# A change to a kernel

A Trainium2 kernel in raw Bass. Each change is traced through the code before it is run; then its result is given, and at the end why.

## The inputs

From the reference program:

~~~python
D_MODEL = 1024
BATCH = 1
SEQ = 1024
DEPTH = 1
HEAD_DIM = 64
NSA_HEADS = 8
NSA_KV_GROUPS = 2
CMP_BLOCK = 32
CMP_STRIDE = 16
CMP_HIDDEN = 256
SLC_BLOCK = 64
SLC_TOPK = 16
WINDOW = 512
FOX_HEADS = 4
DIFF_HEADS = 4
DIFF_QK_DIM = HEAD_DIM // 2
N_GROUPS = 4
EXPERTS_PER_GROUP = 8
N_EXPERTS = N_GROUPS * EXPERTS_PER_GROUP
TOPK_IN_GROUP = 2
D_EXPERT = 256
Q_BLOCK = 128
SLC_Q_BLOCK = 64
RMS_EPS = 1e-6
NEG_INF = -1e30
FORCE_SCORE = 1e4
NSA_Q = NSA_HEADS * HEAD_DIM
NSA_KV = NSA_KV_GROUPS * HEAD_DIM
NSA_GATE = NSA_HEADS * 3
FOX_W = FOX_HEADS * HEAD_DIM
DIFF_W = DIFF_HEADS * HEAD_DIM
MIX_WIDTH = NSA_Q + FOX_W + DIFF_W
IN_WIDTHS = (NSA_Q, NSA_KV, NSA_KV, NSA_KV, NSA_KV, NSA_KV, NSA_KV, NSA_GATE,
             FOX_W, FOX_W, FOX_W, FOX_HEADS, DIFF_W, DIFF_W, DIFF_W)
D_IN = sum(IN_WIDTHS)
kernel_name = "hybrid_nsa_fox_diff_hmoe"
_drawn_inputs = setup_inputs
def setup_inputs(seed: int = 0) -> dict:
    key = jax.random.key(seed)
    ks = jax.random.split(key, 24)
    L, D = DEPTH, D_MODEL
    def nrm(k, shape, fan_in):
        return jax.random.normal(k, shape, jnp.float32) * fan_in ** -0.5
    def small(k, shape, s):
        return s * jax.random.normal(k, shape, jnp.float32)
    return {
        'x': jax.random.normal(ks[0], (BATCH, SEQ, D), jnp.float32),
        'norm_attn': 1.0 + small(ks[1], (L, D), 0.02),
        'w_in': nrm(ks[2], (L, D, D_IN), D),
        'b_gate': small(ks[3], (L, NSA_GATE), 0.02),
        'b_fgt': 2.0 + 2.0 * jax.random.uniform(ks[4], (L, FOX_HEADS), jnp.float32),
        'cmp_k_pe': small(ks[5], (L, CMP_BLOCK, HEAD_DIM), 0.1),
        'cmp_k_w1': nrm(ks[6], (L, CMP_BLOCK * HEAD_DIM, CMP_HIDDEN), CMP_BLOCK * HEAD_DIM),
        'cmp_k_w2': nrm(ks[7], (L, CMP_HIDDEN, HEAD_DIM), CMP_HIDDEN),
        'cmp_v_pe': small(ks[8], (L, CMP_BLOCK, HEAD_DIM), 0.1),
        'cmp_v_w1': nrm(ks[9], (L, CMP_BLOCK * HEAD_DIM, CMP_HIDDEN), CMP_BLOCK * HEAD_DIM),
        'cmp_v_w2': nrm(ks[10], (L, CMP_HIDDEN, HEAD_DIM), CMP_HIDDEN),
        'diff_lambda': small(ks[11], (L, 4, DIFF_QK_DIM), 0.1),
        'diff_subln': 1.0 + small(ks[12], (L, HEAD_DIM), 0.02),
        'w_out': nrm(ks[13], (L, MIX_WIDTH, D), MIX_WIDTH),
        'norm_ffn': 1.0 + small(ks[14], (L, D), 0.02),
        'w_grp': nrm(ks[15], (L, D, N_GROUPS), D),
        'b_grp': small(ks[16], (L, N_GROUPS), 0.01),
        'w_exp': nrm(ks[17], (L, D, N_EXPERTS), D),
        'b_exp': small(ks[18], (L, N_EXPERTS), 0.01),
        'w_e_gate': nrm(ks[19], (L, N_EXPERTS, D, D_EXPERT), D),
        'w_e_up': nrm(ks[20], (L, N_EXPERTS, D, D_EXPERT), D),
        'w_e_down': nrm(ks[21], (L, N_EXPERTS, D_EXPERT, D), D_EXPERT),
        'norm_final': 1.0 + small(ks[22], (D,), 0.02),
    }
def setup_inputs(seed=0):
    import zlib
    import numpy as np
    out = dict(_drawn_inputs(seed))
    spreads = {}
    factors = {'b_gate': 26.283,
     'cmp_k_pe': 25.965,
     'diff_subln': 3.643,
     'b_grp': 19.354,
     'b_exp': 11.136,
     'norm_final': 7.982,
     'b_fgt': 3.186,
     'cmp_v_pe': 3.623,
     'norm_ffn': 3.685}
    for name, (base, spread) in spreads.items():
        noise = np.random.default_rng([zlib.crc32(name.encode()), seed]).standard_normal(out[name].shape)
        drawn = base * np.exp(spread * noise) if base else spread * noise
        out[name] = jnp.asarray(drawn.astype(out[name].dtype))
    for name, factor in factors.items():
        out[name] = (out[name] * factor).astype(out[name].dtype)
    return out
~~~

## The kernel

This version passes the check below. Parts that the changes do not touch are left out, as marked.

~~~python
import numpy as np
import concourse.bass as bass
from concourse import mybir
from contextlib import ExitStack
SEQ, D = 1024, 1024
P = 128
NT = SEQ // P
KC = D // P
HD = 64
VW = HD + 1
NSA_H, FOX_H, DIFF_H = 8, 4, 4
NCMP = 63
EPS = 1e-6
NEG, FLOOR = -1e30, -1e28
LAM_INIT = 0.8 - 0.6
NE, DE = 32, 256
CAP = 96
MAX_OVF = 2 * SEQ // (CAP + 1)
SURE = 2
NB = NE + SURE
RING = 5
EARLY = 8
HOST = (16, 24)
ORDER = [NE // 4 * (n % 4) + n // 4 for n in range(NE)]
TILE = (*ORDER[:HOST[0]], NE, *ORDER[HOST[0]:HOST[1]], NE + 1, *ORDER[HOST[1]:])
LABEL = [ORDER[h - 1] for h in HOST]
LOAD = [n - sum(n >= h + k for k, h in enumerate(HOST)) for n in range(NB)]
# ... lines 28 to 33 stand in the diff
OCOLS = SURE + MAX_OVF + (SURE + MAX_OVF) % 2
ROUT = 36
NGL = 28
WN = (384, 412)
GELU = 2 * (2 / np.pi) ** 0.5
# ... lines 39 to 41 left out
_CW = [("ident", P), ("scale", 16), ("eps", 1), ("dist", SEQ), ("distw", 640), ("distc", 512), ("tri", P), ("tris", P),
       ("fi4", 4), ("fi32", 32), ("tok", 8), ("thr", NTHR), ("ecap", 32), ("jj", MAX_OVF),
       ("e31", 32), ("iota", CAP), ("rows", CAP), ("ocol", OCOLS), ("cvalid", 8), ("slopes", 12), ("kb", 96), ("cb", 16), ("qpos", 8), ("fie", 32)]
# ... lines 45 to 50 left out
class Unit:
    def __init__(self, kind, head, u=0):
# ... lines 53 to 59 left out
        for t in range(NT):
            for c, k in enumerate(range(lo(t), t + 1, 4)):
# ... lines 62 to 67 left out
    def masked(self, k):
        c, j, t0, nt = self.s[k]
# ... lines 70 to 74 left out
class Plan:
    LEAD, DEEP = 6, 1
    def __init__(self):
# ... lines 78 to 86 left out
        for n, x in enumerate(self.units):
# ... lines 88 to 93 left out
            for k, (c, *_) in enumerate(x.s):
# ... lines 95 to 99 left out
        for f, x in enumerate(self.full):
# ... lines 101 to 125 left out
        self.bank, self.before, last = {}, {}, {}
# ... lines 127 to 161 left out
def program(nc, a, out):
# ... lines 163 to 167 left out
    with ctx:
# ... lines 169 to 192 left out
        ssq = small("ssq", [P, 40])
        rstd, nv, nz = (small(n, [P, 40]) for n in ("rstd", "nv", "nz"))
# ... lines 195 to 212 left out
        ZC, ZD, ZE = ZB + 64 * KB, ZB + 89 * KB, ZB + 153 * KB
# ... lines 214 to 299 left out
        YO = at("YO", [P, 2, D], f32, ZD + 56 * KB)
# ... lines 301 to 323 left out
        wrow, wdc = late("wrow", [P, NTILES + 1]), late("wdc", [P, 1])
        whl = late("whl", [P, 2, 2, NT], f32r)
        junk3 = at("junk3", [P, D], f32, ZB + 60 * KB)
        PS = ctx.enter_context(nc.psum_tensor("PS", [P, 8, 512], f32))
# ... lines 328 to 333 left out
        def sem(n):
            return ctx.enter_context(nc.semaphore(n))
# ... lines 336 to 340 left out
        rs_guess = sem("rs_guess")
        rs_mid = sem("rs_mid")
        rs_done = sem("rs_done")
# ... lines 344 to 404 left out
        h_ev = sem("h_ev")
        h_mm = sem("h_mm")
# ... lines 407 to 413 stand in the diff
        m_x1 = sem("m_x1")
        m_gu = sem("m_gu")
# ... lines 416 to 420 left out
        m_dn = sem("m_dn")
        m_y0 = sem("m_y0")
        m_y1 = sem("m_y1")
# ... lines 424 to 433 left out
        k_ss = sem("k_ss")
# ... lines 435 to 440 left out
        M_BANK, O_BANK = PLAN.bank, (6, 7)
        RS_D, RS_H, RS_K = 4, 5, 13
# ... lines 443 to 449 stand in the diff
            def of(self, name):
                return self.names.index(name) + 1
# ... lines 452 to 461 left out
        DV = Events(dve_did, ["sub", "gl", "gc", "nz", "az", "u", "dm", "rd", "er", "g1", "g24", "gcv", "le", "mn", "lf"]
# ... lines 463 to 467 left out
                    + ["gs", "md", "ids", "gsum", "den0", "den", "w1", "w2", "whi", "wlo", "oh_w00", "oh_w01", "oh_w10", "oh_w11",
                       "vz", "cntb", "cmp", "v", "sc", "sca", "top0", "host0", "scb", "sc1", "top1", "host1",
                       "pf0", "f0", "pf1", "f1", "d1", "c1", "c1a", "there", "d2", "c2", "c2b", "place_e", "w_hi", "wrow",
# ... lines 471 to 479 left out
        PEV = Events(pe_did, ["cum", "hk", "trk", "hv", "fx0", "ok", "trv", "fx1", "fx2", "ov", "fx3", "fx4", "fx5",
                              "fx6", "fx7", "rank_a", "rank_b", "idt", "cnt", "wrow", "ido"])
# ... lines 482 to 487 left out
        def _(sp_):
# ... lines 489 to 513 left out
            def load_z(kv, g):
                for part, z in enumerate((zh, zl)):
# ... lines 516 to 537 left out
            def load_unit(x):
                if x.kind == "D":
                    q0, k0 = (HD * x.head + g * P + 32 * x.u for g in (G_QD, G_KD))
                    for b, (qp, kp_) in enumerate(((0, 0), (1, 0), (0, 1))):
# ... lines 542 to 581 left out
            for f, x in enumerate(PLAN.full):
# ... lines 583 to 608 left out
            def load_up(q, e):
                return sp_.dma_start(wgu[q][:].rearrange("p (c k) n -> p c (k n)", k=2),
                                     a["wgu"][e].rearrange("c p n -> p c n"))
# ... lines 612 to 619 stand in the diff
            sp_.wait_ge(dq_done, 8)
            sp_.dma_start(wr[:], a["wr"].rearrange("p (k n) -> p k n", k=KC)).then_inc(router_in, 16)
            sp_.dma_start(gf[:], a["g_ffn"]).then_inc(router_in, 16)
            load_expert(TILE[0], 0)
# ... lines 624 to 629 left out
            for t in range(NT):
                p = t % 2
                if t + 2 < NT:
                    sp_.wait_ge(g_tr, 2 * t + 2)
                    sp_.dma_start(ot[:, p, :], O_d[(t + 2) * P:(t + 3) * P, :]).then_inc(o_in[p], 16)
                    sp_.wait_ge(x2_done, 2 * t + 2)
# ... lines 636 to 662 stand in the diff
            with sp_.Fori(0, MAX_OVF) as j:
                with sp_.If(j < n_ovf):
                    eid = sp_.value_load(info[0:1, bass.ds(j + 1, 1)], min_val=0, max_val=NE - 1)
                    sp_.wait_ge(m_dn, NB)
                    sp_.wait_ge(ovf_y, j + 1)
                    load_up(0, eid).then_inc(ovf_w, 16)
                    load_down(0, eid).then_inc(ovf_w, 16)
            for p in range(2):
                sp_.wait_ge(y_st[p], 16 * NB // 2)
# ... lines 672 to 679 left out
        def _(pool):
# ... lines 681 to 683 left out
            def newton(col, w, n, count):
                y, v, z = (b[:, col:col + w] for b in (rstd, nv, nz))
                def did(ins, k):
                    ins.then_inc(rs_mid, 1)
                    pool.wait_ge(rs_mid, 4 * count + k)
                    apart(pool)
                did(nc.gpsimd.tensor_scalar(out=v, in0=ssq[:, col:col + w], scalar1=1.0 / n, scalar2=EPS,
                                            op0=ALU.mult, op1=ALU.add), 1)
                pool.wait_ge(rs_guess, count + 1)
                apart(pool)
                did(nc.gpsimd.tensor_tensor(out=z, in0=y, in1=y, op=ALU.mult), 2)
                did(nc.gpsimd.tensor_tensor(out=z, in0=z, in1=v, op=ALU.mult), 3)
                did(nc.gpsimd.tensor_scalar(out=z, in0=z, scalar1=-0.5, scalar2=1.5, op0=ALU.mult,
                                            op1=ALU.add), 4)
                nc.gpsimd.tensor_tensor(out=y, in0=y, in1=z, op=ALU.mult).then_inc(rs_done, 1)
            for b, (t, w) in enumerate(A_BATCH):
                pool.wait_ge(ss_done, t + w)
                newton(t, w, D, b)
# ... lines 702 to 787 left out
            newton(8, 32, HD, RS_D)
            for t in range(NT):
                pool.wait_ge(h_ss, t + 1)
                newton(2 + t, 1, D, RS_H + t)
# ... lines 792 to 795 left out
            def gather(n):
                p = n % 2
                col = TILE[n]
                pool.wait_ge(m_tr, n + 1)
                if n == EARLY:
                    pool.wait_ge(dve_did, DV.of("idp"))
                if TILE[n] == NE:
                    pool.wait_ge(dve_did, DV.of("ids_ov"))
                pool.indirect_dma_start(
                    out=XG[0:CAP, p, :], out_offset=None, in_=h2_d,
                    in_offset=bass.IndirectOffsetOnAxis(ap=ids[0:CAP, col:col + 1], axis=0),
                    bounds_check=SEQ - 1, oob_is_err=False).then_inc(xg_in[p], 16)
            def scatter(n):
                p = n % 2
# ... lines 810 to 816 stand in the diff
                    in_=YO[0:CAP, p, :], in_offset=None, bounds_check=SEQ - 1, oob_is_err=False,
                    compute_op=ALU.add).then_inc(y_st[p], 16)
            for n in range(NB):
# ... lines 820 to 825 left out
            for n in range(NB - 4, NB):
                scatter(n)
            for p in range(2):
                pool.wait_ge(y_st[p], 16 * NB // 2)
            n_ovf = pool.value_load(info[0:1, 0:1], min_val=0, max_val=MAX_OVF)
            with pool.Fori(0, MAX_OVF) as j:
                with pool.If(j < n_ovf):
                    pool.wait_ge(ovf_y, j + 1)
                    nc.gpsimd.tensor_copy(out=idc[0:CAP, 0:1], in_=ids[0:CAP, bass.ds(j + NB, 1)]).then_inc(ovf_pool, 1)
                    nc.gpsimd.tensor_copy(out=wdc[0:CAP, 0:1], in_=wrow[0:CAP, bass.ds(j + NB, 1)])                      .then_inc(ovf_pool, 1)
# ... lines 836 to 844 left out
                    pool.indirect_dma_start(
                        out=x2_d, out_offset=bass.IndirectOffsetOnAxis(ap=idc[0:CAP, 0:1], axis=0),
                        in_=YO[0:CAP, 0, :], in_offset=None, bounds_check=SEQ - 1, oob_is_err=False,
# ... lines 848 to 853 stand in the diff
                return nc.scalar.activation(o, i, ACT.Identity, **kw)
            def inv_sqrt(col, w, n, count):
                y = rstd[:, col:col + w]
                nc.scalar.activation(y, ssq[:, col:col + w], ACT.Ln, scale=1.0 / n, bias=C("eps")).then_inc(rs_ln, 1)
                act.wait_ge(rs_ln, count + 1)
                nc.scalar.activation(y, y, ACT.Exp, scale=-0.5).then_inc(rs_guess, 1)
            def split_hi(n, halves=1):
                act.wait_ge(wn_in, 16 * (n + 1))
                w = KC * WN[n] // halves
                for h in range(halves):
                    copy(wnh[:, h * w:(h + 1) * w], wn[:, h * w:(h + 1) * w]).then_inc(wn_hi, 1)
# ... lines 865 to 870 left out
            def squares(b):
                t0, w = A_BATCH[b]
                for t in range(t0, t0 + w):
# ... lines 874 to 876 left out
                    nc.scalar.activation(junk[:], xt[:, t, :], ACT.Square, accum_out=ssq[:, t:t + 1])\
                      .then_inc(ss_done, 1)
                act.wait_ge(ss_done, t0 + w)
                inv_sqrt(t0, w, D, b)
            def a_high(t):
                for c in range(2):
                    act.wait_ge(a_tr, 2 * t + c + 1)
                    copy(hTh[:, 4 * c:4 * c + 4, ts(t, P)],
                         PS[:, 2 * (t % 2) + c, :].rearrange("p (k t) -> p k t", k=4)).then_inc(a_hi, 1)
            def project_copy(h, t):
                act.wait_ge(c_mm, NT * h + t + 1)
                b = 4 + t % 4
                ins = copy(V[:, 6 * h:6 * h + 6, t, 0:HD],
                           PS[:, b, 0:384].rearrange("p (h d) -> p h d", h=6))
                if h:
                    ins = copy(GL[:, t, :], PS[:, b, 384:412])
                ins.then_inc(c_free, 1)
            def w_hi(g, p, k):
                act.wait_ge(w_in[p], k)
                copy(wth[:, p, :], wst[:, p, :]).then_inc(b_whi, 1)
            def t_hi(g, p, j):
                act.wait_ge(t_st[p], 32 * j + 1)
                for h in range(2):
                    act.wait_ge(b_mm, 2 * g + (h + 1))
                    apart(act)
                    nc.scalar.activation(thi[:, p, h * 512:(h + 1) * 512], PS[:, 2 * p + h, :], ACT.Identity,
                                         scale=cst[:, bass.ds(g + COL["scale"][0], 1)]).then_inc(b_hi, 1)
# ... lines 904 to 927 left out
            AC.did("eg", nc.scalar.activation(G24[:].rearrange("p c t -> p t c"), GL[:, :, 0:24], ACT.Exp,
                                              scale=-1.0))
            act.wait_ge(dve_did, DV.of("az"))
            AC.did("ef", nc.scalar.activation(tmpd[:, :, 4:8], tmpd[:, :, 0:4], ACT.Exp, scale=-1.0))
# ... lines 932 to 971 left out
            def exps(x, k):
                c, j, t0, nt = x.s[k]
# ... lines 974 to 979 left out
                if x.kind == "C":
                    ins = nc.scalar.activation(pt[0:HD, (n + 2) % 6, :], PS[0:HD, n % 3, :], ACT.Exp,
                                               scale=C("slopes", x.head, x.head + 1)[0:HD],
# ... lines 983 to 986 left out
                else:
                    h = x.head + (NSA_H if x.kind == "D" else 0)
                    w = 8 * h + j - 4 * c + 4
                    ins = nc.scalar.activation(pt[:, (n + 2) % 6, 0:nt * P], PS[:, n % 3, 0:nt * P], ACT.Exp,
                                               scale=C("slopes", h, h + 1), bias=C("kb", w, w + 1))
                ins.then_inc(p_ready, 1)
            def wo_high(r):
                act.wait_ge(wo_in, 16 * 4)
                copy(woh[:, r, :], wraw[:, r, :]).then_inc(wo_hi, 1)
            for slot_ in SLOTS:
                for x, k in PLAN.s_at.get(slot_, ()):
                    exps(x, k)
                if slot_ == 1:
                    act.wait_ge(b_free, 4 + 32)
                    copy(identr[:], ident)
                    copy(trimr[:], C("tris"), scale=NEG).then_inc(trim_set, 1)
                if 0 <= slot_ - PLAN.diff0 - 2 < 16 and (slot_ - PLAN.diff0) % 2 == 0:
                    wo_high((slot_ - PLAN.diff0 - 2) // 2)
            def o_high(t, p, halves=(0, 1)):
                for c in halves:
                    act.wait_ge(g_tr, 2 * t + (c + 1))
                    copy(oth[:, p, 4 * c:4 * c + 4, :].rearrange("p k t -> p (k t)"), PS[:, c, :]).then_inc(g_hi, 1)
# ... lines 1009 to 1013 left out
            AC.did("trisr", copy(trisr[:], C("tris")))
            AC.did("onesr", copy(onesr[:], ones[:]))
            def sumsq(t):
                act.wait_ge(x2_done, 2 * t + 2)
                nc.scalar.activation(junk2[:], x2[:, t % 2, :], ACT.Square, accum_out=ssq[:, 2 + t:3 + t])\
# ... lines 1019 to 1021 left out
            def hT_copy(t):
                for c in range(2):
                    act.wait_ge(h_tr, 2 * t + c + 1)
                    copy(h2T[:, 4 * c:4 * c + 4, :].rearrange("p k t -> p (k t)"), PS[:, 4 + c, :]).then_inc(h_ev, 1)
# ... lines 1026 to 1035 left out
            def x_copy(p):
                return copy(XT[:, p, 0:4, :].rearrange("p k t -> p (k t)"), PS[:, 0, 0:4 * CAP])
            def m_x(n):
                act.wait_ge(m_tr, n + 3)
                x_copy(n % 2).then_inc(m_x0, 1)
            def m_exp(n):
                act.wait_ge(m_cl, n + 1)
                nc.scalar.activation(ge[:], ge[:], ACT.Exp, scale=-1.0).then_inc(m_e, 1)
            def m_out(n):
                p = n % 2
                act.wait_ge(m_dn, n + 1)
                if n >= 2:
                    act.wait_ge(y_st[p], 16 * (n // 2))
                col = TILE[n]
                if n == 0:
                    act.wait_ge(dve_did, DV.of("wrow"))
                if n == EARLY:
# ... lines 1053 to 1063 stand in the diff
                    for p in range(2):
                        act.wait_ge(x2_st[p], 16 * NT // 2)
                    act.wait_ge(h_xg, 2 * NT)
                else:
                    act.wait_ge(pe_did, PEV.of("wrow"))
                for c in range(2):
                    copy(wdh[l % 2][:, c, :], wdn[SLOT[l]][:, c, :]).then_inc(m_whi, 1)
            m_x(0)
            m_split_hi(0)
            for n in range(NB):
                m_exp(n)
                if n + 1 < NB:
                    m_x(n + 1)
                if n:
                    m_out(n - 1)
                if n + 1 < NB and LOAD[n + 1] != LOAD[n]:
                    m_split_hi(LOAD[n + 1])
            m_out(NB - 1)
            n_ovf = act.value_load(info[0:1, 0:1], min_val=0, max_val=MAX_OVF)
            with act.Fori(0, MAX_OVF) as j:
                with act.If(j < n_ovf):
                    act.wait_ge(y_st[0], 16 * NB // 2)
# ... lines 1086 to 1088 left out
                    for c in range(2):
                        copy(wdh[0][:, c, :], wdn[0][:, c, :]).then_inc(ovf_act, 1)
                    act.wait_ge(ovf_dve, 11 * j + 2)
                    nc.scalar.activation(ge[:], ge[:], ACT.Exp, scale=-1.0).then_inc(ovf_act, 1)
                    act.wait_ge(ovf_pe, 3 * j + 3)
                    copy(YO[0:CAP, 0, 0:512], PS[0:CAP, 5, :], scale=wdc[0:CAP, 0:1]).then_inc(ovf_act, 1)
            for b, (t0, w) in enumerate(K_BATCH):
                for t in range(t0, t0 + w):
                    act.wait_ge(k_in[t], 16)
                    if t:
                        act.wait_ge(k_ss, t)
                    nc.scalar.activation(junk3[:], xf[:, t, :], ACT.Square, accum_out=ssq[:, t:t + 1])\
                      .then_inc(k_ss, 1)
                act.wait_ge(k_ss, t0 + w)
                inv_sqrt(t0, w, D, RS_K + b)
        @block.vector
        def _(dve):
            V_ = nc.vector
            lk = Count()
            def chain(ins):
                v = lk.next()
                ins.then_inc(link, 1)
                dve.wait_ge(link, v)
            dve.sem_inc(a_free, 4)
            dve.sem_inc(b_free, 4)
            dve.sem_inc(m_y0, 1)
            dve.sem_inc(m_y1, 1)
            dve.wait_ge(gbc_in, 16)
            def normal(t):
                dve.wait_ge(rs_done, 1 + sum(t >= x for x, _ in A_BATCH[1:]))
                if t >= 2:
                    dve.wait_ge(a_tr, 2 * t - 2)
                V_.scalar_tensor_tensor(out=xn[:, t % 2, :], in0=xt[:, t, :], scalar=rstd[:, t:t + 1],
# ... lines 1122 to 1168 left out
            D_("nz", V_.tensor_scalar(out=td(0), in0=z, scalar1=-1.0, scalar2=None, op0=ALU.mult))
# ... lines 1170 to 1393 left out
            dve.wait_ge(rs_done, RS_D + 1)
# ... lines 1395 to 1403 left out
            def normalise(t):
                dve.wait_ge(rs_done, RS_H + t + 1)
# ... lines 1406 to 1408 left out
            def logits(t):
                dve.wait_ge(rs_done, RS_H + t + 1)
# ... lines 1411 to 1448 left out
            def lists(t0, t1, tag):
                ts_, n = slice(t0, t1), t1 - t0
                for k in range(2):
                    tt(f"tok{k}{tag}", oh_tok[:, k, ts_], onehot[:, k, ts_], bc(C("tok", t0, t1), NE), ALU.mult)
# ... lines 1453 to 1519 left out
            fi32, col = C("fi32"), [slice(c, c + 1) for c in LABEL]
            src = 5 % 2
            inc = vt[:, src, 16:]
# ... lines 1523 to 1529 stand in the diff
                D1("host0", host0, sc, ALU.is_equal, top)
                D1("scb", sc[:, col[1]], sc[:, col[1]], ALU.add, 0.75)
                STT("sc1", sc, host0, -1000.0, sc, ALU.mult, ALU.add)
                red("top1", top, sc, ALU.max)
                D1("host1", host1, sc, ALU.is_equal, top)
                tt("pf0", pf, host0, fi32, ALU.mult)
# ... lines 1536 to 1541 stand in the diff
                D1("there", pf, con1, ALU.is_equal, f1)
                STT("d2", dv_, con1, con1[:, col[1]], pf, ALU.subtract, ALU.mult)
                tt("c2", con2, con1, dv_, ALU.subtract)
                D_("c2b", V_.tensor_copy(out=con2[:, col[1]], in_=f1))
                D_("place_e", V_.tensor_scalar(out=place_e[0:1, :], in0=con2[0:1, :], scalar1=-1.0, scalar2=float(NE),
                                               op0=ALU.mult, op1=ALU.add))
            def first_weights():
                dve.wait_ge(pe_did, PEV.of("wrow"))
                D_("w_hi", V_.tensor_copy(out=wrow[0:CAP, 0:NE], in_=PS[0:CAP, 4, 64:64 + NE]))
                tt("wrow", wrow[0:CAP, 0:NE], wrow[0:CAP, 0:NE], PS[0:CAP, 4, 64 + NE:64 + 2 * NE], ALU.add)
            def count_rest():
# ... lines 1553 to 1556 left out
                for i, k in enumerate((1, 2, 4, 8, 16)):
# ... lines 1558 to 1570 left out
            def swap_weights():
                tt("w_by", picked[0:CAP], moved[0:CAP], over_e(wrow[0:CAP, 0:NE]), ALU.mult)
                red("w_at", by_group(pf[0:CAP])[:, :, 0:6], picked[0:CAP], ALU.add)
                D_("wrp", V_.tensor_copy(out=late_(wrow[0:CAP, 0:NE]), in_=by_group(pf[0:CAP])[:, :, 0:6]))
# ... lines 1575 to 1602 left out
            def tile_columns(k):
                eq = in_tile[:, :, :, 0, :]
                for h, tag in enumerate(("in_whi", "in_wlo")):
# ... lines 1606 to 1619 left out
            def overflow_ids():
# ... lines 1621 to 1623 left out
                D_("wo_hi", V_.tensor_copy(out=wrow[0:CAP, NE:NTILES], in_=po[:, 1]))
                tt("wrow_ov", wrow[0:CAP, NE:NTILES], wrow[0:CAP, NE:NTILES], po[:, 2], ALU.add)
            def x_copy(p):
                return V_.tensor_copy(out=XT[:, p, 4:8, :].rearrange("p k t -> p (k t)"), in_=PS[:, 1, 0:4 * CAP])
            def m_x(n):
                dve.wait_ge(m_tr, n + 3)
                x_copy(n % 2).then_inc(m_x1, 1)
            def halves(p):
                return PS[:, 2 + p, 0:2 * CAP], PS[:, 2 + p, 2 * CAP:4 * CAP]
            def m_gate(n):
                gate, up = halves(n % 2)
                dve.wait_ge(m_gu, n + 1)
                V_.tensor_scalar(out=ge[:], in0=gate, scalar1=MIN_ARG, scalar2=None, op0=ALU.max).then_inc(m_cl, 1)
                if n < NB - 1:
                    m_x(n + 1)
                dve.wait_ge(m_e, n + 1)
                chain(V_.tensor_scalar(out=gd[:], in0=ge[:], scalar1=1.0, scalar2=None, op0=ALU.add))
                chain(V_.reciprocal(out=gd[:], in_=gd[:]))
                chain(V_.tensor_tensor(out=gd[:], in0=gd[:], in1=gate, op=ALU.mult))
                hi, lo = (x[:, n % 2].rearrange("p c t -> p (c t)") for x in (aTh, aTl))
                chain(V_.tensor_tensor(out=gd[:], in0=gd[:], in1=up, op=ALU.mult))
                chain(V_.tensor_copy(out=hi, in_=gd[:]))
                V_.tensor_tensor(out=lo, in0=gd[:], in1=hi.bitcast(f32), op=ALU.subtract).then_inc(m_act, 1)
            def m_split_lo(l):
                for c in range(2):
                    dve.wait_ge(m_whi, 2 * l + c + 1)
                    V_.tensor_tensor(out=wdl[SLOT[l]][:, c, :], in0=wdn[SLOT[l]][:, c, :],
                                     in1=wdh[l % 2][:, c, :].bitcast(f32), op=ALU.subtract).then_inc(m_wlo, 1)
            def m_out(n):
                p = n % 2
                dve.wait_ge(m_dn, n + 1)
# ... lines 1655 to 1664 stand in the diff
            for n in range(NB):
                m_gate(n)
                if n + 1 < NB and LOAD[n + 1] != LOAD[n]:
                    m_split_lo(LOAD[n + 1])
# ... lines 1669 to 1690 left out
            m_out(NB - 1)
            n_ovf = dve.value_load(info[0:1, 0:1], min_val=0, max_val=MAX_OVF)
            with dve.Fori(0, MAX_OVF) as j:
                with dve.If(j < n_ovf):
                    dve.wait_ge(y_st[0], 16 * NB // 2)
# ... lines 1696 to 1715 left out
                        V_.tensor_tensor(out=wdl[0][:, c, :], in0=wdn[0][:, c, :], in1=wdh[0][:, c, :].bitcast(f32),
                                         op=ALU.subtract).then_inc(ovf_dve, 1)
                    dve.wait_ge(ovf_pe, 3 * j + 3)
# ... lines 1719 to 1740 stand in the diff
        @block.tensor
        def _(pe_):
            mm, tp = nc.tensor.matmul, nc.tensor.transpose
# ... lines 1744 to 1752 left out
            def project(h, t):
# ... lines 1754 to 1760 left out
                for x, w in ((hTh, 0), (hTl, 0), (hTh, 1)):
                    if t == 0 and w == 1:
                        pe_.wait_ge(wn_split, 2 + h)
                    for k in range(KC):
                        ins = mm(o, x[:, k, t * P:(t + 1) * P], wv[w][:, k, :],
                                 start=(k == 0 and x is hTh and w == 0), stop=(k == KC - 1 and w == 1))
                ins.then_inc(c_mm, 1)
            def pair_of_groups(j, between=None):
                for p in range(2):
                    pe_.wait_ge(b_split, 2 * j + (p + 1))
                    for h in range(2):
                        pe_.wait_ge(b_free, 4 * j + (2 * p + h + 1))
                        for k in range(KC):
                            for w, x in ((wth, hTh), (wth, hTl), (wtl, hTh)):
                                ins = mm(PS[:, 2 * p + h, :], w[:, p, k * P:(k + 1) * P],
# ... lines 1776 to 1791 left out
            def prefix(o, tri, src, before, w):
                mm(o[:, 0:NT * w], C(tri), src, start=True, stop=False)
                return mm(o[:, 0:NT * w], ones[:], before, start=False, stop=True)
# ... lines 1795 to 1799 left out
            def hidden(kv, n):
                pe_.wait_ge(dve_did, DV.of("b1" + n))
                for c in range(16):
                    ins = mm(PS[:, 4, 0:256], blk[:, c, :], w1[:, kv, c, :], start=(c == 0), stop=(c == 15))
# ... lines 1804 to 1809 left out
            def spread(*ns):
                for n in ns:
# ... lines 1812 to 1816 left out
                    PEV.did(f"fx{n}", mm(PS[:, (7, 5)[n % 2], :], ones[:], dg[:, n % 4], start=True, stop=True))
# ... lines 1818 to 1886 left out
            def scores(x, k):
                c, j, t0, nt = x.s[k]
# ... lines 1889 to 1915 left out
            def values(x, k):
                c, j, t0, nt = x.s[k]
# ... lines 1918 to 1992 left out
            def count_tokens(t0, t1, tag):
# ... lines 1994 to 1996 left out
                for t in range(t0, t1):
                    n = NT - 1 - t
                    if n:
                        mm(rank[:, (t + 1) * NE:], onesr[:], memb[:, t, :].unsqueeze(1).broadcast_to([P, n, NE]),
                           start=(t == 0), stop=False, skip_group_check=True)
                ins = mm(rank[:, t0 * NE:t1 * NE], trisr[:], memb[:, t0:t1].rearrange("p t e -> p (t e)"),
                         start=False, stop=(t1 == NT), skip_group_check=True)
                if t0:
                    PEV.did("rank_b" if t1 == NT else "rank_a", ins)
            def project(t, h, ks):
                for k in ks:
                    for x, w in ((oth, woh), (oth, wol), (otl, woh)):
                        ins = mm(PS[:, 2 + h, :], x[:, t % 2, k, :], w[:, k, h * 512:(h + 1) * 512],
# ... lines 2010 to 2036 left out
            def token_lists(t0, t1, tag):
                for k in range(2):
                    pe_.wait_ge(dve_did, DV.of(f"in_row{k}{tag}"))
                    for t in range(t0, t1):
                        ins = mm(PS[0:CAP, 4, 0:NE], in_row[:, k, t, :], oh_tok[:, k, t, :],
# ... lines 2042 to 2046 left out
            for t in range(NT):
                ins = mm(PS[:, 6, 0:NE], onesr[:], memb[:, t, :], start=(t == 0), stop=(t == NT - 1))
            PEV.did("cnt", ins)
            for k in range(2):
                pe_.wait_ge(dve_did, DV.of(f"oh_w{k}1"))
                for t in range(NT):
                    ins = mm(PS[0:CAP, 4, 64:64 + 2 * NE], in_row[:, k, t, :],
                             oh_w[:, k, t].rearrange("p h e -> p (h e)"),
                             start=(k == 0 and t == 0), stop=(k == 1 and t == NT - 1))
            PEV.did("wrow", ins)
            def overflow_ids():
                pe_.wait_ge(dve_did, DV.of("wrow"))
                for k in range(2):
                    pe_.wait_ge(dve_did, DV.of(f"ov_row{k}"))
                    for t in range(NT):
                        ins = mm(PS[0:CAP, 4, 128:128 + 3 * OCOLS], in_row[:, k, t, :],
# ... lines 2063 to 2072 left out
            def up_product(p, q):
                for c in range(KC):
                    for f in range(4):
                        for h in range(2):
                            lo = f * P + h * HD
                            ins = mm(PS[h * HD:(h + 1) * HD, 2 + p, f * CAP:(f + 1) * CAP],
# ... lines 2079 to 2091 stand in the diff
                pe_.wait_ge(xg_in[n % 2], 16 * (n // 2 + 1))
                x_transposes(n % 2).then_inc(m_tr, 1)
            def m_up(n):
# ... lines 2095 to 2108 stand in the diff
                if n + 1 < NB:
                    m_transposes(n + 1)
                if n == 11:
# ... lines 2112 to 2114 left out
            m_down(NB - 1)
            pe_.wait_ge(m_y0, NB + 1)
            pe_.wait_ge(m_y1, NB + 1)
            n_ovf = pe_.value_load(info[0:1, 0:1], min_val=0, max_val=MAX_OVF)
            with pe_.Fori(0, MAX_OVF) as j:
                with pe_.If(j < n_ovf):
# ... lines 2121 to 2127 left out
                    down_product(0, 0).then_inc(ovf_pe, 1)
# ... lines 2129 to 2132 left out
def constants():
    c = np.zeros((P, CONSTS), np.float32)
    p = np.arange(P)[:, None]
    def put(name, v):
        s, e = COL[name]
        c[:, s:e] = np.broadcast_to(np.asarray(v, np.float32).reshape(-1, e - s) if np.ndim(v) else v, (P, e - s))
    put("ident", np.eye(P))
    d = p - np.arange(SEQ)[None] + (SEQ - P)
    put("dist", np.where(d >= 0, -d, NEG))
    d = p - np.arange(640)[None] + 512
    put("distw", np.where((d >= 0) & (d < 512), -d, NEG))
    d = (p[:, :, None] + P * np.arange(NT)[None, :, None]) - (16 * np.arange(64)[None, None] + 31)
    put("distc", np.where(d >= 0, -d, FLOOR).reshape(P, 512))
    m = np.arange(P)[None]
    put("tri", p <= m)
    put("tris", p < m)
    sc = np.ones((P, 16))
# ... lines 2150 to 2154 left out
    c[:, COL["scale"][0]:COL["scale"][1]] = sc
    put("slopes", [slope(h, NSA_H) for h in range(NSA_H)] + [slope(h, DIFF_H) for h in range(DIFF_H)])
    all_slopes = np.array([slope(h, NSA_H) for h in range(NSA_H)] + [slope(h, DIFF_H) for h in range(DIFF_H)])
    put("kb", (all_slopes[None, :, None] * (p[:, :, None] + P * (np.arange(8) - 6)[None, None])).reshape(P, 96))
    put("cb", (all_slopes[None, :NSA_H, None] * (16 * p[:, :, None] + 31 - 256 - 512 * np.arange(2)[None, None]))
        .reshape(P, 16))
# ... lines 2161 to 2167 stand in the diff
    put("ocol", NE + np.arange(OCOLS))
    put("rows", rank - (CAP - 1) / 2)
    put("thr", CAP * np.arange(1, NTHR + 1))
    put("ecap", CAP * np.arange(NE) - (CAP - 1) / 2)
    put("jj", np.arange(MAX_OVF))
    put("e31", CAP * (NE - 1 - np.arange(NE)))
    put("eps", EPS)
    put("cvalid", (p + P * np.arange(8)[None]) >= 31)
    return c
def layout(i):
    w = i["w_in"][0]
    at, cols = 0, {}
    for n, k in zip(_NAMES, _WIDTHS):
        cols[n] = w[:, at:at + k]
        at += k
    t = np.concatenate([cols[n] for n in ("kc", "vc", "q", "fq", "ks", "kw", "fk", "dq", "dk")], 1)
    wt = t.reshape(KC, P, 16, P).transpose(2, 1, 0, 3).reshape(16, P, SEQ)
    n0 = np.concatenate([cols["vs"], cols["vw"], cols["fv"][:, :P]], 1)
    n1 = np.concatenate([cols["fv"][:, P:], cols["dv"], cols["gate"], cols["ff"]], 1)
    kp = lambda x: x.reshape(-1, P, x.shape[-1]).transpose(1, 0, 2).reshape(P, -1)
    row = lambda x: np.broadcast_to(x.reshape(1, -1), (P, x.size))
    pe = [i[n][0].reshape(16, P).T for n in ("cmp_k_pe", "cmp_v_pe")]
    wo = i["w_out"][0].reshape(4, 2, P, D).transpose(0, 2, 1, 3).reshape(4, P, 2 * D)
    gu = np.concatenate([i["w_e_gate"][0], i["w_e_up"][0]], 2)
    return {
        "x": i["x"][0], "g_attn": row(i["norm_attn"]), "consts": constants(),
        "gbias": row(np.concatenate([i["b_gate"][0], i["b_fgt"][0]])),
        "rbias": row(np.concatenate([i["b_grp"][0], i["b_exp"][0]])),
        "subln": row(i["diff_subln"]), "lam": row(i["diff_lambda"]),
        "wn0": kp(n0), "wn1": kp(n1), "wt": wt,
        "w2k": kp(i["cmp_k_w2"][0]), "w2v": kp(i["cmp_v_w2"][0]), "pe": np.concatenate(pe, 1),
        "w1": np.stack([kp(i["cmp_k_w1"][0]), kp(i["cmp_v_w1"][0])]),
        "wo": wo, "wr": kp(np.concatenate([i["w_grp"][0], i["w_exp"][0]], 1)), "g_ffn": row(i["norm_ffn"]),
# ... lines 2201 to 2204 left out
def kernel(**inputs):
    import concourse.bacc as bacc
    from concourse.bass_utils import run_bass_kernel_spmd
    arrays = {k: np.ascontiguousarray(v) for k, v in layout({k: np.asarray(v) for k, v in inputs.items()}).items()}
# ... lines 2209 to 2215 left out
~~~

## The check

Each version is built for the chip and then run in the instruction-level simulator with its race detector on. The run must end, and the outputs must be finite and agree with the reference within bounds. A version can fail by a data race, a semaphore race, a deadlock, NaN or inf, wrong values, a read of memory that it has not written, or a refusal by the build. The simulator fills memory that was never written with NaN and refuses most reads of bytes that still belong to an earlier tile.

## Change 1, to the kernel above

~~~diff
--- before.py
+++ after.py
@@ -28,6 +28,7 @@
 DONE = [NB - 1 - LOAD[::-1].index(l) for l in range(NE)]
 SLOT = [l % 5 for l in range(NE)]
 USE = [SLOT[:l + 1].count(SLOT[l]) for l in range(NE)]
+BANK = [0 if n == NB - 1 else 5 for n in range(NB)]
 PREV = [max((k for k in range(l) if SLOT[k] == SLOT[l]), default=None) for l in range(NE)]
 NTHR = (SEQ - 1) // CAP
 NTILES = NB + MAX_OVF
@@ -407,7 +408,8 @@
         h_lg = sem("h_lg")
         router_in = sem("router_in")
         h_st = [sem(f"h_st{p}") for p in range(2)]
-        we_in = [sem(f"we_in{q}") for q in range(RING)]
+        wu_in = [sem(f"wu_in{q}") for q in range(RING)]
+        wd_in = [sem(f"wd_in{q}") for q in range(RING)]
         xg_in = [sem(f"xg_in{p}") for p in range(2)]
         m_tr = sem("m_tr")
         m_x0 = sem("m_x0")
@@ -443,7 +445,7 @@
         ROUTES = ((0, 4, "0"), (4, 6, "1"), (6, 8, "2"))
         LISTS = ((0, 6, "a"), (6, NT, "b"))
         A_BATCH = ((0, 1), (1, 1), (2, 2), (4, 4))
-        K_BATCH = ((0, 2), (2, 3), (5, 2), (7, 1))
+        K_BATCH = ((0, 1), (1, 2), (3, 2), (5, 2), (7, 1))
         class Events:
             def __init__(self, s, names):
                 self.s, self.names, self.n = s, names, 0
@@ -612,8 +614,8 @@
             def load_down(q, e):
                 return sp_.dma_start(wdn[q][:], a["wdn"][e].rearrange("c p n -> p c n"))
             def load_expert(e, q):
-                load_up(q, e).then_inc(we_in[q], 16)
-                load_down(q, e).then_inc(we_in[q], 16)
+                load_up(q, e).then_inc(wu_in[q], 16)
+                load_down(q, e).then_inc(wd_in[q], 16)
             sp_.wait_ge(pv_done, PLAN.pieces)
             for p in range(2):
                 sp_.dma_start(xr[:, p, :], a["x"][p * P:(p + 1) * P, :]).then_inc(r_in[p], 16)
@@ -636,27 +638,29 @@
                     sp_.dma_start(xr[:, p, :], a["x"][(t + 2) * P:(t + 3) * P, :]).then_inc(r_in[p], 16)
                 x2_store(t)
                 if t == 1:
-                    load_up(1, TILE[1]).then_inc(we_in[1], 16)
+                    load_up(1, TILE[1]).then_inc(wu_in[1], 16)
                 if t == 3:
-                    load_down(1, TILE[1]).then_inc(we_in[1], 16)
+                    load_down(1, TILE[1]).then_inc(wd_in[1], 16)
                 if t + 1 == NT:
                     sp_.wait_ge(g_mm, 2 * NT)
-                    load_down(2, TILE[2]).then_inc(we_in[2], 16)
+                    load_down(2, TILE[2]).then_inc(wd_in[2], 16)
                 h2_store(t, p)
-            load_up(2, TILE[2]).then_inc(we_in[2], 16)
+            load_up(2, TILE[2]).then_inc(wu_in[2], 16)
             sp_.wait_ge(xg_in[0], 16)
-            load_down(3, TILE[3]).then_inc(we_in[3], 16)
-            load_up(3, TILE[3]).then_inc(we_in[3], 16)
+            load_down(3, TILE[3]).then_inc(wd_in[3], 16)
+            load_up(3, TILE[3]).then_inc(wu_in[3], 16)
             sp_.wait_ge(h_lg, 8)
             load_expert(TILE[4], 4)
             for l in range(5, NE):
-                sp_.wait_ge(m_dn, DONE[PREV[l]] + 1)
+                sp_.wait_ge(m_gu, DONE[PREV[l]] + 1)
                 e = ORDER[l]
                 if l >= EARLY:
                     if l == EARLY:
                         sp_.wait_ge(dve_did, DV.of("place_e"))
                     e = sp_.value_load(place_e[0:1, e:e + 1], min_val=0, max_val=NE - 1)
-                load_expert(e, SLOT[l])
+                load_up(SLOT[l], e).then_inc(wu_in[SLOT[l]], 16)
+                sp_.wait_ge(m_dn, DONE[PREV[l]] + 1)
+                load_down(SLOT[l], e).then_inc(wd_in[SLOT[l]], 16)
             sp_.wait_ge(m_dn, DONE[NE - 1 - SLOT[::-1].index(3)] + 1)
             sp_.dma_start(gfin[:], a["g_fin"]).then_inc(gfin_in, 16)
             n_ovf = sp_.value_load(info[0:1, 0:1], min_val=0, max_val=MAX_OVF)
@@ -810,7 +814,7 @@
                 col = TILE[n]
                 pool.wait_ge(m_y0, n + 2)
                 pool.wait_ge(m_y1, n + 2)
-                if n >= 1:
+                if 1 <= n < NB - 1:
                     pool.wait_ge(y_st[1 - p], 16 * ((n + 1) // 2))
                 pool.indirect_dma_start(
                     out=x2_d, out_offset=bass.IndirectOffsetOnAxis(ap=ids[0:CAP, col:col + 1], axis=0),
@@ -848,6 +852,9 @@
                         compute_op=ALU.add).then_inc(ovf_sc, 16)
                     pool.wait_ge(ovf_sc, 16 * j + 16)
                     pool.sem_inc(ovf_y, 1)
+            for b, (t0, w) in enumerate(K_BATCH):
+                pool.wait_ge(k_ss, t0 + w)
+                newton(t0, w, D, RS_K + b)
         @block.scalar
         def _(act):
             def copy(o, i, **kw):
@@ -1053,11 +1060,11 @@
                     act.wait_ge(dve_did, DV.of("wrp"))
                 if TILE[n] == NE:
                     act.wait_ge(dve_did, DV.of("wrow_ov"))
-                copy(YO[0:CAP, p, 0:512], PS[0:CAP, 5, :], scale=wrow[0:CAP, col:col + 1]).then_inc(m_y0, 1)
+                copy(YO[0:CAP, p, 0:512], PS[0:CAP, BANK[n], :], scale=wrow[0:CAP, col:col + 1]).then_inc(m_y0, 1)
                 if n < NB - 1:
-                    copy(YO[0:CAP, p, 512:D], PS[0:CAP, 6, :], scale=wrow[0:CAP, col:col + 1]).then_inc(m_y1, 1)
+                    copy(YO[0:CAP, p, 512:D], PS[0:CAP, BANK[n] + 1, :], scale=wrow[0:CAP, col:col + 1]).then_inc(m_y1, 1)
             def m_split_hi(l):
-                act.wait_ge(we_in[SLOT[l]], 32 * USE[l])
+                act.wait_ge(wd_in[SLOT[l]], 16 * USE[l])
                 if l >= 2:
                     act.wait_ge(m_dn, DONE[l - 2] + 1)
                 elif l == 1:
@@ -1523,7 +1530,7 @@
             D1 = lambda n, o, i, op, x: D_(n, V_.tensor_scalar(out=o, in0=i, scalar1=x, scalar2=None, op0=op))
             STT = lambda n, o, i, x, j, op0, op1: D_(n, V_.scalar_tensor_tensor(out=o, in0=i, scalar=x, in1=j, op0=op0,
                                                                               op1=op1))
-            def choose_hosts():
+            def first_host():
                 STT("sc", sc, vt[:, 0, 16:], 1.0, C("fie"), ALU.min, ALU.mult)
                 D1("sca", sc[:, col[0]], sc[:, col[0]], ALU.add, 0.5)
                 red("top0", top, sc, ALU.max)
@@ -1536,6 +1543,7 @@
                 red("f0", f0, pf, ALU.add)
                 tt("pf1", pf, host1, fi32, ALU.mult)
                 red("f1", f1, pf, ALU.add)
+            def choose_hosts():
                 STT("d1", dv_, fi32, float(NE - LABEL[0]), host0, ALU.subtract, ALU.mult)
                 tt("c1", con1, fi32, dv_, ALU.subtract)
                 D_("c1a", V_.tensor_copy(out=con1[:, col[0]], in_=f0))
@@ -1655,10 +1663,11 @@
                 if n >= 2:
                     dve.wait_ge(y_st[p], 16 * (n // 2))
                 col = TILE[n]
-                V_.tensor_scalar(out=YO[0:CAP, p, 512:D], in0=PS[0:CAP, 6, :], scalar1=wrow[0:CAP, col:col + 1],
+                V_.tensor_scalar(out=YO[0:CAP, p, 512:D], in0=PS[0:CAP, BANK[n] + 1, :], scalar1=wrow[0:CAP, col:col + 1],
                                  scalar2=None, op0=ALU.mult).then_inc(m_y1, 1)
+            first_host()
+            m_x(0)
             choose_hosts()
-            m_x(0)
             first_weights()
             m_split_lo(0)
             moved_columns()
@@ -1719,22 +1728,11 @@
                     V_.tensor_scalar(out=YO[0:CAP, 0, 512:D], in0=PS[0:CAP, 6, :], scalar1=wdc[0:CAP, 0:1],
                                      scalar2=None, op0=ALU.mult).then_inc(ovf_dve, 1)
             dve.wait_ge(gfin_in, 16)
-            def k_roots(b):
-                t0, w = K_BATCH[b]
-                y, v, z = (x[:, t0:t0 + w] for x in (rstd, nv, nz))
-                dve.wait_ge(k_ss, t0 + w)
-                chain(V_.tensor_scalar(out=v, in0=ssq[:, t0:t0 + w], scalar1=1.0 / D, scalar2=EPS, op0=ALU.mult,
-                                       op1=ALU.add))
-                dve.wait_ge(rs_guess, RS_K + b + 1)
-                chain(V_.tensor_tensor(out=z, in0=y, in1=y, op=ALU.mult))
-                chain(V_.tensor_tensor(out=z, in0=z, in1=v, op=ALU.mult))
-                chain(V_.tensor_scalar(out=z, in0=z, scalar1=-0.5, scalar2=1.5, op0=ALU.mult, op1=ALU.add))
-                chain(V_.tensor_tensor(out=y, in0=y, in1=z, op=ALU.mult))
             def k_final(t):
                 V_.scalar_tensor_tensor(out=xf[:, t, :], in0=xf[:, t, :], scalar=rstd[:, t:t + 1],
                                         in1=gfin[:], op0=ALU.mult, op1=ALU.mult).then_inc(k_out, 1)
             for b, (t0, w) in enumerate(K_BATCH):
-                k_roots(b)
+                dve.wait_ge(rs_done, RS_K + b + 1)
                 for t in range(t0, t0 + w):
                     dve.wait_ge(k_in[t], 16)
                     k_final(t)
@@ -2079,13 +2077,13 @@
                                      wgu[q][:, c, lo:lo + HD], XT[:, p, c, :],
                                      start=(c == 0 and f == 0), stop=(c == KC - 1), skip_group_check=True)
                 return ins
-            def down_product(p, l):
+            def down_product(p, l, b=5):
                 hi, lo = wdh[l % 2], wdl[SLOT[l]]
                 for h in range(2):
                     cols = slice(h * 512, (h + 1) * 512)
                     for c in range(2):
                         for x, w in ((aTh, hi), (aTl, hi), (aTh, lo)):
-                            ins = mm(PS[0:CAP, 5 + h, :], x[:, p, c, :], w[:, c, cols],
+                            ins = mm(PS[0:CAP, b + h, :], x[:, p, c, :], w[:, c, cols],
                                      start=(c == 0 and x is aTh and w is hi), stop=(c == 1 and w is lo))
                 return ins
             def m_transposes(n):
@@ -2095,14 +2093,15 @@
                 pe_.wait_ge(m_x0, n + 1)
                 pe_.wait_ge(m_x1, n + 1)
                 l = LOAD[n]
-                pe_.wait_ge(we_in[SLOT[l]], 32 * USE[l])
+                pe_.wait_ge(wu_in[SLOT[l]], 16 * USE[l])
                 up_product(n % 2, SLOT[l]).then_inc(m_gu, 1)
             def m_down(n):
                 pe_.wait_ge(m_act, n + 1)
                 pe_.wait_ge(m_wlo, 2 * LOAD[n] + 2)
-                pe_.wait_ge(m_y0, n + 1)
-                pe_.wait_ge(m_y1, n + 1)
-                down_product(n % 2, LOAD[n]).then_inc(m_dn, 1)
+                if n < NB - 1:
+                    pe_.wait_ge(m_y0, n + 1)
+                    pe_.wait_ge(m_y1, n + 1)
+                down_product(n % 2, LOAD[n], BANK[n]).then_inc(m_dn, 1)
             m_transposes(0)
             for n in range(NB):
                 m_up(n)
@@ -2161,7 +2160,7 @@
     put("qpos", p + P * (np.arange(NT) % 4)[None] - 256)
     put("fi4", 4 - np.arange(4))
     put("fi32", NE - np.arange(NE))
-    put("fie", np.where([e in ORDER[EARLY:] for e in range(NE)], NE - np.arange(NE), 0))
+    put("fie", np.where([e in ORDER[EARLY:NE - 2] for e in range(NE)], NE - np.arange(NE), 0))
     put("tok", p + P * np.arange(8)[None] - SEQ)
     rank = np.arange(CAP) // 6 + 16 * (np.arange(CAP) % 6)
     put("iota", rank)
~~~

### Trace

1. The hunks, in order.
   - `BANK`: 5 for every tile, 0 for n = 33 (NB = 34).
   - Semaphores `we_in` become `wu_in` and `wd_in`, five each.
   - `K_BATCH` becomes five batches.
   - SP loads: gate/up count on `wu_in`, down on `wd_in`. In the ring, up waits `m_gu` and down waits `m_dn`.
   - `scatter`: the wait on the other parity's `y_st` is dropped for n = 33.
   - Pool gains `newton` for the K batches. DVE loses `k_roots` and waits `rs_done`.
   - ACT and DVE `m_out` read `BANK[n]` and `BANK[n] + 1`. `m_split_hi` waits `wd_in`.
   - `choose_hosts` is split, with `m_x(0)` between the parts.
   - `down_product` takes a bank. `m_up` waits `wu_in`. `m_down(33)` loses its `m_y0` and `m_y1` waits.
   - `fie` leaves out the last two experts of `ORDER`.

2. Weight counts. SLOT is l % 5 and USE is 1 for l = 0..4.
   - Load 1 puts 16 on `wu_in[1]` at t == 1 and 16 on `wd_in[1]` at t == 3. Readers wait `16 * USE[l]` = 16.
   - For l = 5 the count is 32 on slot 0. The increments are one per semaphore per use.
   - Can two loads of one semaphore be in flight? Load 5's up waits `m_gu >= 1`, and `m_up(0)` had already waited `wu_in[0] >= 16`. Load 5's down waits `m_dn >= 1`, behind `m_split_hi(0)`. The counts cannot mix.

3. Reuse of the bytes in the ring.
   - `wgu[q]` is read by `up_product`, whose last use of the slot increments `m_gu` to DONE + 1, so the earlier refill is covered.
   - `wdn[q]` is read by ACT for `wdh` and by DVE for `wdl`. `m_down` waits `m_wlo`, and the refill waits `m_dn`, so both reads come first.
   - Deadlock? SP for l = 5 needs `m_gu >= 1`, then `m_dn >= 1`. Tile 0 needs load 0 and, since PE issues `m_down(0)` behind `m_up(1)`, load 1's gate/up, both earlier in SP's order. Near the end, l = 31 needs the last tile of load 26, whose weights came earlier in SP's order. No cycle.

4. Hosts. The event names run `sc, sca, top0, host0, scb, sc1, top1, host1, pf0, f0, pf1, f1, d1`, and the code still issues them so. `m_x(0)` uses `m_x1`, not the event list, and touches `XT` and bank 1. The `place_e` wait of SP is still fed later, and `dv_` is computed in the second part from `host0`, written in the first. The order of definitions and calls is consistent.

5. K batches on Pool.
   - The counts are four A batches (0..3), RS_D = 4, RS_H = 5..12 and RS_K = 13..17, so `rs_mid` waits `4 * 13 + k` follow on. `rs_done` reaches 13 after H, and DVE waits 14..18.
   - ACT `inv_sqrt(..., RS_K + b)` raises `rs_guess` to 14..18, and `newton` waits `count + 1`.
   - Batches (0,1), (1,2), (3,2), (5,2), (7,1) cover 0..7 once. `ssq` is complete at `k_ss >= t0 + w`.
   - The removed `chain` waits protected DVE's own steps. Pool's first four steps wait `rs_mid` after each, and the fifth increments `rs_done`. The in-place write of `xf` by `k_final` follows the Square read through `k_ss` and `rs_done`.
   - The operands are SBUF [P, w] fp32, legal for Pool.

6. Banks of the last tile. `m_down(33)` writes banks 0 and 1.
   - Their previous contents are the transposes of tile 33, read by ACT (bank 0) and DVE (bank 1). `m_up(33)` waits `m_x0 >= 34` and `m_x1 >= 34`, and PE issues `m_down(33)` after it, so both reads are finished.
   - Meanwhile ACT may read banks 5 and 6 for tile 32, which are different banks. The Trainium skill's page on PSUM treats conflicts per bank and quadrant, so no collision arises.
   - Overflow transposes come after `m_y0, NB + 1` and `m_y1, NB + 1`, which need every increment, 1 + 34.

7. Who increments `m_y1`? DVE gives 1 at the start. ACT gives one per tile for `if n < NB - 1`, so tiles 0..32. DVE's `m_out(NB - 1)` gives the one for tile 33. The value should be 34 after tile 32 and 35 after tile 33.
   - Before the change, `m_down(33)` waited `m_y1 >= 34`. ACT's increment for tile 32 therefore preceded `m_dn` = 34, and DVE waits `m_dn >= 34`. That ordered the two engines' increments.
   - That wait is gone for n = 33. Is there another path from ACT's second copy of tile 32 to DVE's multiply of tile 33?

8. Follow every edge into DVE's `m_out(33)`.
   - `m_dn >= 34`: `m_down(33)` needs `m_act >= 34` and `m_wlo >= 64`. `m_act` needs `m_exp(33)`, which ACT issues before `m_out(32)` (loop body n = 33: `m_exp(n)`, then `m_out(n - 1)`). `m_wlo` needs `m_split_hi(31)`, issued in ACT's body n = 32, earlier still.
   - `y_st[1] >= 256`: p = 1, `16 * (33 // 2)`. It is met by scatters 1, 3, .., 31. Scatter 31 waits `m_y0 >= 33`, `m_y1 >= 33` and `y_st[0] >= 256`, which concern tile 31 and scatter 30, not tile 32.
   - DVE's earlier work waits on `m_e` and `m_whi`, both from ACT instructions ahead of `m_out(32)`. Lines 1669 to 1690 are left out; the fault rests on the edges printed.
   No printed edge puts ACT's tile 32 increment before DVE's tile 33 increment.

9. The consumer is Pool's `scatter(32)`: `pool.wait_ge(m_y1, 34)`. With `m_y1` at 33 (tile 31 finished), either ACT's increment for tile 32 or DVE's for tile 33 can make 34. The wait on `m_y0 >= 34` vouches only for ACT's first copy, columns 0:512. If DVE's lands first, the scatter may read `YO[0:CAP, 0, 512:D]` before ACT writes it. Timing usually favours ACT, since scatter 31 must complete its roughly 2 µs DMA before DVE proceeds, but ACT's copy and that DMA are parallel and unordered. A wait that two unordered increments can meet is the result.

10. The last scatter. `scatter(33)` no longer waits `y_st[0] >= 272`, so both accumulates into `x2_d` can be in flight.
    - The Trainium skill's page on DMA says that an accumulate reads and later writes its destination with nothing held between, so shared rows would lose an addition.
    - Do they share rows? ORDER[30] = 8 * 2 + 7 = 23 and ORDER[31] = 8 * 3 + 7 = 31. They lie in groups 2 and 3, and the names `w_grp` and `TOPK_IN_GROUP` suggest one group per token. The `fie` edit keeps these two experts from being hosts, hence in place. Rows then appear disjoint, with empty slots apparently pushed out of bounds by the `- SEQ` in `tok`.
    - The choice of group is not printed, and whether a race check treats the indirect target as the whole of `x2_d` is unknown. This is a second possible fault, a data race.

11. Ranking. Steps 2 to 6 close. The `m_y1` pairing in steps 7 to 9 is lost on every schedule and is met at `scatter(32)`, before the overlap of step 10 at `scatter(33)`. Values in the simulated timing would probably come out right, so a race report is the likelier way to fail than wrong numbers. The forecast is a semaphore race on `m_y1`, with the unordered accumulates next.

Verdict before the run: it fails with a semaphore race (chance of passing: 28 in 100).

### Result

The version failed with a semaphore race.

~~~text
SemaphoreRace: DVE (I-8012) increments semaphore 219:m_y1 from 34 to 35 and is not ordered after Pool (I-2578)'s wait for it >= 34, which can be met by Activation (I-4628) (incremented it to 34) and also by this update: on hardware the wait may pass after either.
~~~

## Trying a fix

Steps 7 to 9 found this. Activation I-4628 is tile 32's second copy, raising `m_y1` to 34; DVE I-8012 is tile 33's multiply, raising it to 35; Pool I-2578 is the wait of `scatter(32)`. DVE must first wait for 34, which leaves `m_down(33)` free.

~~~diff
--- before.py
+++ after.py
@@ -1664,4 +1664,5 @@
                     dve.wait_ge(y_st[p], 16 * (n // 2))
                 col = TILE[n]
+                dve.wait_ge(m_y1, n + 1)
                 V_.tensor_scalar(out=YO[0:CAP, p, 512:D], in0=PS[0:CAP, BANK[n] + 1, :], scalar1=wrow[0:CAP, col:col + 1],
                                  scalar2=None, op0=ALU.mult).then_inc(m_y1, 1)
~~~

For n = 33 the new wait asks for 34: the initial 1 plus 33 increments from ACT. DVE's increment then follows those that Pool's wait counts. ACT's `m_out(32)` needs `m_dn` 33 and `y_st[0]` 256, neither fed by DVE's last multiply, so no cycle arises. The remaining risk is step 10: scatters 32 and 33 may be reported as a data race on `x2_d`, although experts 23 and 31 appear to have disjoint rows. Chance of passing: 75 in 100.

The patched version passed the check.

The run confirms that DVE's wait for `m_y1` at 34 removes the reported race; the patched version was not run on a chip. It cures the fault: only ACT's increments can now bring the count to 34. `m_down(33)` keeps its freedom, but DVE's multiply for tile 33 can no longer overlap ACT's second copy of tile 32. The pass does not prove the other hunks one by one, nor that scatters 32 and 33 touch disjoint rows of `x2_d`.

## Why change 1 failed

An increment that a wait did not count but that could meet it in place of a counted one is safe only when it is ordered after that wait or after the increments that the wait counted. This follows from the wait being for at least a count. Before the change, the wait of `m_down(33)` gave the second order, through PE and `m_dn`, though it was a wait of neither producer.

On a chip the code allows harm: the scatter could read `YO[0:CAP, 0, 512:D]` before ACT writes it, since `m_y0` vouches only for columns 0:512. DVE must first wait for scatter 31's DMA, so ACT likely wins mostly; not run.

The trace in hindsight. The forecast was right. Steps 7 to 9 decided it, and they hold. Step 8 left lines 1669 to 1690 open; the message confirms that nothing there supplies the order. Step 10's second possible fault, overlapping accumulates of scatters 32 and 33, is still open in the patched version, which also lacks the `y_st` wait. The check did not object there; whether the rows are disjoint rests on a group choice that is not printed, and the simulator's pass settles nothing about the chip.

To carry over. When a wait on a shared counter is removed from one engine, check whether it also ordered increments that other engines make. For each wait left on that counter, list every increment that could meet it. Each one that the wait does not count must be ordered after the wait or after the increments that it does count.
